# A change to a kernel

A Trainium2 kernel in Tile. Each change is traced through the code before it is run; then its result is given, and at the end why.

## The reference

~~~python
import jax
import jax.numpy as jnp
from jax import lax
import numpy as np
D_MODEL = 1024
BATCH = 1
SEQ = 512
DEPTH = 1
GRID_W = 64
HEAD_DIM = 64
NA_HEADS = 8
NA_WIN_H = 8
NA_WIN_W = 16
GQA_HEADS = 8
GQA_KV_HEADS = 2
Q_BLOCK = 128
ROPE_THETA = 10000.0
PEER_HEADS = 8
PEER_NKEYS = 128
PEER_EXPERTS = PEER_NKEYS * PEER_NKEYS
PEER_QDIM = 256
PEER_HALF = PEER_QDIM // 2
PEER_TOPK = 16
PEER_CHUNK = 128
EPS = 1e-6
NA_WIDTH = NA_HEADS * HEAD_DIM
GQA_Q_WIDTH = GQA_HEADS * HEAD_DIM
GQA_KV_WIDTH = GQA_KV_HEADS * HEAD_DIM
IN_SPLITS = (NA_WIDTH, NA_WIDTH, NA_WIDTH, GQA_Q_WIDTH, GQA_KV_WIDTH, GQA_KV_WIDTH, D_MODEL, D_MODEL)
IN_WIDTH = sum(IN_SPLITS)
IN_SPLIT_POINTS = tuple(int(p) for p in np.cumsum(IN_SPLITS)[:-1])
kernel_name = "hybrid_natten_gqa_peer_encoder"
def rmsnorm(x, g):
    xf = x.astype(jnp.float32)
    y = xf * lax.rsqrt(jnp.mean(xf * xf, axis=-1, keepdims=True) + EPS)
    return (y * g.astype(jnp.float32)).astype(x.dtype)
def neighbourhood_attention(q, k, v, rpb):
    b, s, h, dh = q.shape
    rows = s // GRID_W
    kh = min(NA_WIN_H, rows)
    q = q.reshape(b, rows, GRID_W, h, dh)
    k = k.reshape(b, rows, GRID_W, h, dh)
    v = v.reshape(b, rows, GRID_W, h, dh)
    r = jnp.arange(rows)
    row_start = jnp.clip(r - kh // 2, 0, rows - kh)
    key_rows = row_start[:, None] + jnp.arange(kh)[None, :]
    k_g = k[:, key_rows]
    v_g = v[:, key_rows]
    c = jnp.arange(GRID_W)
    col_start = jnp.clip(c - NA_WIN_W // 2, 0, GRID_W - NA_WIN_W)
    in_win = (c[None, :] >= col_start[:, None]) & (c[None, :] < col_start[:, None] + NA_WIN_W)
    dr = key_rows - r[:, None] + (NA_WIN_H - 1)
    dc = jnp.clip(c[None, :] - c[:, None], -(NA_WIN_W - 1), NA_WIN_W - 1) + (NA_WIN_W - 1)
    bias = rpb[:, dr[:, None, :, None], dc[None, :, None, :]].astype(jnp.float32)
    scores = jnp.einsum("brqhd,brkwhd->bhrqkw", q, k_g).astype(jnp.float32) * (dh ** -0.5) + bias[None]
    scores = jnp.where(in_win[:, None, :], scores, -jnp.inf)
    probs = jax.nn.softmax(scores.reshape(b, h, rows, GRID_W, kh * GRID_W), axis=-1)
    probs = probs.reshape(b, h, rows, GRID_W, kh, GRID_W).astype(v.dtype)
    out = jnp.einsum("bhrqkw,brkwhd->brqhd", probs, v_g)
    return out.reshape(b, s, h * dh)
def _rotate(x, ang):
    half = x.shape[-1] // 2
    x1, x2 = x[..., :half], x[..., half:]
    cos = jnp.cos(ang)[None, :, None, :]
    sin = jnp.sin(ang)[None, :, None, :]
    return jnp.concatenate([x1 * cos - x2 * sin, x2 * cos + x1 * sin], axis=-1)
def axial_rope(x):
    b, s, h, dh = x.shape
    sec = dh // 2
    nf = sec // 2
    t = jnp.arange(s)
    inv = ROPE_THETA ** (-jnp.arange(nf, dtype=jnp.float32) / nf)
    ang_r = (t // GRID_W).astype(jnp.float32)[:, None] * inv[None, :]
    ang_c = (t % GRID_W).astype(jnp.float32)[:, None] * inv[None, :]
    xf = x.astype(jnp.float32)
    out = jnp.concatenate([_rotate(xf[..., :sec], ang_r), _rotate(xf[..., sec:], ang_c)], axis=-1)
    return out.astype(x.dtype)
def gqa_attention(q, k, v):
    b, s, h, dh = q.shape
    hkv = k.shape[2]
    grp = h // hkv
    nblk = s // Q_BLOCK
    qb = q.reshape(b, nblk, Q_BLOCK, hkv, grp, dh).transpose(1, 0, 2, 3, 4, 5)
    scale = dh ** -0.5
    def block(qblk):
        sc = jnp.einsum("bqngd,bknd->bngqk", qblk, k).astype(jnp.float32) * scale
        p = jax.nn.softmax(sc, axis=-1).astype(v.dtype)
        return jnp.einsum("bngqk,bknd->bqngd", p, v)
    out = lax.map(block, qb)
    return out.transpose(1, 0, 2, 3, 4, 5).reshape(b, s, h * dh)
def peer(xn, w_q, sub_keys, u, v):
    b, s, d = xn.shape
    t = b * s
    xt = xn.reshape(t, d)
    q = (xt @ w_q).reshape(t, PEER_HEADS, 2, PEER_HALF)
    sc = jnp.einsum("thpc,hpnc->thpn", q, sub_keys).astype(jnp.float32)
    top_s, top_i = lax.top_k(sc, PEER_TOPK)
    cand_s = (top_s[:, :, 0, :, None] + top_s[:, :, 1, None, :]).reshape(t, PEER_HEADS, PEER_TOPK * PEER_TOPK)
    cand_i = (top_i[:, :, 0, :, None] * PEER_NKEYS + top_i[:, :, 1, None, :]).reshape(t, PEER_HEADS, PEER_TOPK * PEER_TOPK)
    best_s, best_pos = lax.top_k(cand_s, PEER_TOPK)
    idx = jnp.take_along_axis(cand_i, best_pos, axis=-1)
    gate = jax.nn.softmax(best_s, axis=-1)
    nchunk = t // PEER_CHUNK
    x_c = xt.reshape(nchunk, PEER_CHUNK, d)
    i_c = idx.reshape(nchunk, PEER_CHUNK, PEER_HEADS * PEER_TOPK)
    g_c = gate.reshape(nchunk, PEER_CHUNK, PEER_HEADS * PEER_TOPK)
    def chunk(args):
        xc, ic, gc = args
        uc = u[ic]
        act = jnp.einsum("cd,ced->ce", xc, uc).astype(jnp.float32)
        hid = (jax.nn.gelu(act, approximate=False) * gc).astype(xc.dtype)
        return jnp.einsum("ce,ced->cd", hid, v[ic])
    out = lax.map(chunk, (x_c, i_c, g_c))
    return out.reshape(b, s, d)
def setup_inputs(seed: int = 0) -> dict:
    key = jax.random.key(seed)
    ks = jax.random.split(key, 16)
    f32 = jnp.float32
    nrm = lambda k, shape, scale: jax.random.normal(k, shape, f32) * scale
    return {
        "x": nrm(ks[0], (BATCH, SEQ, D_MODEL), 1.0),
        "norm1_g": 1.0 + nrm(ks[1], (DEPTH, D_MODEL), 0.1),
        "w_in": nrm(ks[2], (DEPTH, D_MODEL, IN_WIDTH), D_MODEL ** -0.5),
        "na_rpb": nrm(ks[3], (DEPTH, NA_HEADS, 2 * NA_WIN_H - 1, 2 * NA_WIN_W - 1), 0.5),
        "gqa_q_norm_g": 1.0 + nrm(ks[4], (DEPTH, HEAD_DIM), 0.1),
        "gqa_k_norm_g": 1.0 + nrm(ks[5], (DEPTH, HEAD_DIM), 0.1),
        "w_proj_a": nrm(ks[6], (DEPTH, NA_WIDTH, D_MODEL), NA_WIDTH ** -0.5),
        "w_proj_b": nrm(ks[7], (DEPTH, GQA_Q_WIDTH, D_MODEL), GQA_Q_WIDTH ** -0.5),
        "w_out": nrm(ks[8], (DEPTH, D_MODEL, D_MODEL), D_MODEL ** -0.5),
        "norm2_g": 1.0 + nrm(ks[9], (DEPTH, D_MODEL), 0.1),
        "peer_w_q": nrm(ks[10], (DEPTH, D_MODEL, PEER_HEADS * PEER_QDIM), D_MODEL ** -0.5),
        "peer_sub_keys": nrm(ks[11], (DEPTH, PEER_HEADS, 2, PEER_NKEYS, PEER_HALF), PEER_HALF ** -0.5),
        "peer_u": nrm(ks[12], (DEPTH, PEER_EXPERTS, D_MODEL), D_MODEL ** -0.5),
        "peer_v": nrm(ks[13], (DEPTH, PEER_EXPERTS, D_MODEL), PEER_HEADS ** -0.5),
        "norm_f_g": 1.0 + nrm(ks[14], (D_MODEL,), 0.1),
    }
def reference(x, norm1_g, w_in, na_rpb, gqa_q_norm_g, gqa_k_norm_g, w_proj_a, w_proj_b, w_out,
              norm2_g, peer_w_q, peer_sub_keys, peer_u, peer_v, norm_f_g):
    b, s, _ = x.shape
    for l in range(DEPTH):
        h = rmsnorm(x, norm1_g[l])
        proj = h @ w_in[l]
        qa, ka, va, qb, kb, vb, ga, gb = jnp.split(proj, IN_SPLIT_POINTS, axis=-1)
        ya = neighbourhood_attention(
            qa.reshape(b, s, NA_HEADS, HEAD_DIM),
            ka.reshape(b, s, NA_HEADS, HEAD_DIM),
            va.reshape(b, s, NA_HEADS, HEAD_DIM),
            na_rpb[l])
        qh = axial_rope(rmsnorm(qb.reshape(b, s, GQA_HEADS, HEAD_DIM), gqa_q_norm_g[l]))
        kh = axial_rope(rmsnorm(kb.reshape(b, s, GQA_KV_HEADS, HEAD_DIM), gqa_k_norm_g[l]))
        yb = gqa_attention(qh, kh, vb.reshape(b, s, GQA_KV_HEADS, HEAD_DIM))
        merged = jax.nn.sigmoid(ga) * (ya @ w_proj_a[l]) + jax.nn.sigmoid(gb) * (yb @ w_proj_b[l])
        x = x + merged @ w_out[l]
        x = x + peer(rmsnorm(x, norm2_g[l]), peer_w_q[l], peer_sub_keys[l], peer_u[l], peer_v[l])
    return rmsnorm(x, norm_f_g)
_drawn_inputs = setup_inputs
def setup_inputs(seed=0):
    import zlib
    import numpy as np
    out = dict(_drawn_inputs(seed))
    spreads = {}
    factors = {'gqa_q_norm_g': 4.656, 'gqa_k_norm_g': 4.395}
    for name, (base, spread) in spreads.items():
        noise = np.random.default_rng([zlib.crc32(name.encode()), seed]).standard_normal(out[name].shape)
        drawn = base * np.exp(spread * noise) if base else spread * noise
        out[name] = jnp.asarray(drawn.astype(out[name].dtype))
    for name, factor in factors.items():
        out[name] = (out[name] * factor).astype(out[name].dtype)
    return out
~~~

## The kernel

This version passes the check below. Parts that the changes do not touch are left out, as marked.

~~~python
from contextlib import ExitStack
import numpy as np
import concourse.bass as bass
import concourse.bacc as bacc
import concourse.tile as tile
from concourse import mybir
from concourse.masks import make_identity
from concourse._compat import with_exitstack
F32 = mybir.dt.float32
F32R = mybir.dt.float32r
I32 = mybir.dt.int32
U32 = mybir.dt.uint32
# ... lines 13 to 15 left out
AX = mybir.AxisListType
PSUM = bass.MemoryType.PSUM
DRAM = bass.MemoryType.DRAM
P = 128
S = 512
D = 1024
NT = 4
KD = 8
H = 8
DH = 64
NK = 128
TOPK = 16
EPS = 1e-6
# ... lines 29 to 36 stand in the diff
CAND = ((0, 16), (16, 8), (24, 5), (29, 4), (33, 3))
NCAND = 50
@with_exitstack
def tile_block(ctx, tc, x, out, g1, g2, gfr, gq, gk, w_in, w_a, w_b, w_o, w_q,
               rpb, keys, u_rows, u_blk, v_blk, rope_c, rope_s, mask, iota):
# ... lines 42 to 44 left out
    vec = nc.vector
    pool = nc.gpsimd
    const = ctx.enter_context(tc.tile_pool(name="const", bufs=1))
    wp = ctx.enter_context(tc.tile_pool(name="wp", bufs=4))
    xp = ctx.enter_context(tc.tile_pool(name="xp", bufs=1))
# ... lines 50 to 70 stand in the diff
        act(hi, src, AF.Copy, scale=scale)
        if isinstance(scale, float) and scale == 1.0:
            vec.tensor_tensor(out=lo, in0=src, in1=hi.bitcast(F32), op=ALU.subtract)
        else:
            vec.scalar_tensor_tensor(out=lo, in0=src, scalar=scale, in1=hi.bitcast(F32),
                                     op0=ALU.mult, op1=ALU.subtract)
    def acc3(ps, pairs, pin=False):
# ... lines 78 to 84 left out
    def rstd_of(ss, n, width, p, dst=None):
        m = p.tile([P, n], F32, name="ms")
        vec.tensor_scalar(out=m, in0=ss, scalar1=1.0 / width, scalar2=EPS, op0=ALU.mult, op1=ALU.add)
        r = p.tile([P, n], F32, name="rstd") if dst is None else dst
        t = p.tile([P, n], F32, name="rt")
        act(r, m, AF.Sqrt)
        vec.reciprocal(out=r, in_=r)
        vec.tensor_tensor(out=t, in0=r, in1=r, op=ALU.mult)
        vec.tensor_tensor(out=t, in0=t, in1=m, op=ALU.mult)
        vec.tensor_scalar(out=t, in0=t, scalar1=-0.5, scalar2=1.5, op0=ALU.mult, op1=ALU.add)
        vec.tensor_tensor(out=r, in0=r, in1=t, op=ALU.mult)
        return r
    dp = ctx.enter_context(tc.tile_pool(name="dp", bufs=1, space=DRAM))
    bdram = dp.tile([H, P, 512], F32, name="bdram")
    gdram = dp.tile([P, TD // CH, P * CH], F32, name="gdram")
    def rstd_int(ss, shape, width, p, tag):
        m = p.tile(shape, F32, name="rm" + tag)
        vec.tensor_scalar(out=m, in0=ss, scalar1=1.0 / width, scalar2=EPS, op0=ALU.mult, op1=ALU.add)
        r = p.tile(shape, F32, name="rr" + tag)
        t = p.tile(shape, F32, name="rt" + tag)
        vec.tensor_copy(out=t, in_=m.bitcast(I32))
        vec.tensor_scalar(out=r.bitcast(I32), in0=t, scalar1=-0.5, scalar2=1597463007.0,
                          op0=ALU.mult, op1=ALU.add)
        vec.tensor_scalar(out=m, in0=m, scalar1=-0.5, scalar2=None, op0=ALU.mult)
        for _ in range(4):
            vec.tensor_tensor(out=t, in0=r, in1=r, op=ALU.mult)
            vec.tensor_tensor(out=t, in0=t, in1=m, op=ALU.mult)
            vec.scalar_tensor_tensor(out=r, in0=t, scalar=1.5, in1=r, op0=ALU.add, op1=ALU.mult)
        return r
    x_t = xp.tile([P, NT, D], F32, name="x_t")
    nc.sync.dma_start(x_t[:, 0], x[0:P])
# ... lines 116 to 128 stand in the diff
            for k in range(4):
                nc.tensor.transpose(ps[:, k * P:(k + 1) * P],
                                    src[:, (kk * 4 + k) * P:(kk * 4 + k + 1) * P], ident)
            sl = (slice(None), slice(kk * 4, kk * 4 + 4), slice(tt * P, (tt + 1) * P))
            split(xh[sl], xl[sl], ps.rearrange("p (k t) -> p k t", k=4))
    def proj_T(piece, eng=pool):
        hi, lo = load_split(piece, eng)
        ps = psm.tile([P, S], F32, name="ps_mm")
# ... lines 137 to 144 stand in the diff
            for k in range(KD):
                hi, lo = pieces[k // 4]
                sl = slice((k % 4) * 256, (k % 4 + 1) * 256)
                lh, ll = lhs(k, tt)
# ... lines 149 to 154 stand in the diff
    with ExitStack() as pa:
# ... lines 156 to 199 stand in the diff
            g5 = g.rearrange("p (s h f) -> p s h f", s=2, h=2)
            for hf in range(2):
                for sec in range(2):
                    o = sec * 32 + hf * 16
# ... lines 204 to 217 left out
        def stack_T(stk, dst, tt):
            ps = psa.tile([P, S], F32, name="ps_t")
            for j in range(4):
                nc.tensor.transpose(ps[:, j * P:(j + 1) * P], stk[:, j].bitcast(F32), ident)
            for j in range(4):
# ... lines 223 to 281 stand in the diff
                lhs = qs[h % 4][:, qt * P:(qt + 1) * P]
                mm(ps, lhs, kkh[kv], start=True, stop=False)
                mm(ps, lhs, kkl[kv], start=False, stop=True)
                nm = sm.tile([P, 1], F32, name="nm")
# ... lines 286 to 292 stand in the diff
                vec.reciprocal(out=ri, in_=sm_)
                vec.tensor_scalar(out=pr_, in0=pr_, scalar1=ri, scalar2=None, op0=ALU.mult)
                pt = psa.tile([P, S], F32, name="ps_t")
                for kt in range(NT):
                    nc.tensor.transpose(pt[:, kt * P:(kt + 1) * P], pr_[:, kt * P:(kt + 1) * P], ident)
                split(pth[:, :, q2 * P:(q2 + 1) * P], ptl[:, :, q2 * P:(q2 + 1) * P],
                      pt.rearrange("p (k q) -> p k q", k=NT))
            po = psa.tile([P, S], F32, name="ps_o")
            for kt in range(NT):
# ... lines 302 to 318 stand in the diff
                    pool.tensor_tensor(
                        out=bias[:, hh, kd].rearrange("p (r c) -> p r c", r=8),
                        in0=bv[:, :, off:off + 32],
                        in1=msk[:, kd].rearrange("p (r c) -> p r c", r=8), op=ALU.add)
# ... lines 323 to 341 left out
            for qt in range(NT):
                ws = WSTART[qt]
                ps = psa.tile([P, S], F32, name="ps_s")
                for hh in range(2):
                    lhs = qS[hh][:, qt * P:(qt + 1) * P]
# ... lines 347 to 353 stand in the diff
                    vec.tensor_tensor_reduce(
                        out=sb[:, hh * 256:(hh + 1) * 256].rearrange("p (c r) -> p c r", r=8),
                        in0=ps[:, hh * 256:(hh + 1) * 256].rearrange("p (c r) -> p c r", r=8),
                        in1=bias[:, hh, KIND[qt]].rearrange("p (r c) -> p c r", r=8),
                        scale=1.0, scalar=-3.0e38, op0=ALU.add, op1=ALU.max,
                        accum_out=mx[:, hh:hh + 1])
                vec.tensor_scalar(out=nm, in0=mx, scalar1=-1.0, scalar2=None, op0=ALU.mult)
                for hh in range(2):
                    act(sb[:, hh * 256:(hh + 1) * 256], sb[:, hh * 256:(hh + 1) * 256], AF.Exp,
                        bias=nm[:, hh:hh + 1], accum_out=sums[:, qt, hh:hh + 1])
# ... lines 364 to 370 stand in the diff
                    vec.tensor_copy(out=pts, in_=pt)
                for hh in range(2):
                    for kt in range(2):
# ... lines 374 to 377 left out
                        else:
                            v = vs[:, qt - 1 + kt]
                        hc = (2 * c + hh) * DH
                        mm(po[:, qt * P + hh * DH:qt * P + (hh + 1) * DH],
                           pts[:, (hh * 2 + kt) * P:(hh * 2 + kt + 1) * P], v[:, hc:hc + DH],
# ... lines 383 to 389 stand in the diff
            for tt in range(NT):
# ... lines 391 to 443 stand in the diff
                               wt[1][:, base + k * P:base + (k + 1) * P], y[k][0], y[k][1])
                              for k in range(4)])
# ... lines 446 to 454 stand in the diff
                return mer[k][0][:, tt * P:(tt + 1) * P], mer[k][1][:, tt * P:(tt + 1) * P]
            def emit_x(tt, ps, blk=blk):
                xs = x_t[:, tt, blk * 256:(blk + 1) * 256]
# ... lines 458 to 464 stand in the diff
            r = rstd_of(st, 1, D, sm, rs3 if tt == ND else None)
            xn = pm.tile([P, D], F32, name="xn")
# ... lines 467 to 473 stand in the diff
    codeV = gp.tile([P, P], I32, name="codeV")
    gateG = gp.tile([P, P], F32, name="gateG")
    gelu_bl = []
    def layer1(j, keep, eng, pin=False):
        uh, ul = load_split(u_blk[j], eng)
        ps = psm.tile([P, S], F32, name="ps_mm")
        acc3(ps[:, :TD], [(uh[:, k * P:(k + 1) * P], ul[:, k * P:(k + 1) * P],
                           xh[:, k, :TD], xl[:, k, :TD]) for k in range(KD)], pin)
# ... lines 482 to 493 stand in the diff
        vec.tensor_copy(out=iox, in_=iota_t[:, :NCAND].unsqueeze(2).broadcast_to([P, NCAND, TOPK]))
        def topk(vals, idx, src, w):
            vec.max(out=vals[:, 0:8], in_=src)
            vec.max_index(out=idx[:, 0:8], in_max=vals[:, 0:8], in_values=src)
# ... lines 498 to 512 left out
        def scores(h):
# ... lines 514 to 522 left out
            for t2 in range(2):
                ps = psb.tile([P, S], F32, name="ps_s", bufs=4)
                for z in range(4):
                    tt, half = t2 * 2 + z // 2, z % 2
# ... lines 527 to 531 left out
        def select(sc, n, bvs, cds):
# ... lines 533 to 550 left out
            for z in range(n):
                eq = sp.tile([P, NCAND, TOPK], BF16, name="eq")
                vec.tensor_tensor(out=eq, in0=iox, in1=bf[:, z].unsqueeze(1).broadcast_to([P, NCAND, TOPK]),
                                  op=ALU.is_equal)
                eqc = sp.tile([P, NCAND, TOPK], F32, name="eqc")
                pool.tensor_tensor(out=eqc, in0=eq,
# ... lines 557 to 579 stand in the diff
                if nbl[0] < NB:
                    gelu_bl.append(layer1(nbl[0], blp, eng, pin))
                    nbl[0] += 1
        for h in range(H):
            sc = scores(h)
            select(sc, NT, lambda z: bv[:, z, h], lambda z: codes[:, z, h])
# ... lines 586 to 613 stand in the diff
                t = ch * CH + t4 * 4
                pk = ijg[t // P]
                c = t % P
                oi = stp.tile([P, 4, P], F32, name="oh_i")
                oj = stp.tile([P, 4, P], F32, name="oh_j")
                bc = lambda z: ijb[t // P][:, z, c:c + 4]
# ... lines 620 to 632 stand in the diff
                    bj = stp.tile([P, P, 4], BF16, name="bh_j")
                    vec.tensor_tensor(out=bj, in0=io4, in1=bc(1).unsqueeze(1).broadcast_to([P, P, 4]),
                                      op=ALU.is_equal)
                    act(oj, bj.rearrange("p i t -> p t i"), AF.Copy)
                ps = psb.tile([P, S], F32, name="ps_s", bufs=4)
                for z in range(4):
                    mm(ps[:, z * P:(z + 1) * P], oi[:, z], oj[:, z], start=True, stop=True)
# ... lines 640 to 658 stand in the diff
    yg = gp.tile([P, D], F32, name="yg")
# ... lines 660 to 670 stand in the diff
        hh = dq.tile([P, TD], F32R, name="hh")
        hl = dq.tile([P, TD], F32R, name="hl")
# ... lines 673 to 679 stand in the diff
            for st_, mv in ((hh, vh), (hh, vl), (hl, vh)):
                for hf in range(2):
                    mm(accs[tt][hf], st_[:, ts_], mv[:, hf * S:(hf + 1) * S],
                       start=j == 0 and st_ is hh and mv is vh,
# ... lines 684 to 686 left out
    def gather_u(p):
# ... lines 688 to 692 left out
        vec.scalar_tensor_tensor(out=jk, in0=t, scalar=1.0, in1=xg, op0=ALU.mult, op1=ALU.mult,
                                 accum_out=actg[:, p:p + 1])
# ... lines 695 to 699 left out
        vec.scalar_tensor_tensor(out=yg, in0=t, scalar=hidg[:, p:p + 1], in1=yg, op0=ALU.mult, op1=ALU.add)
    def act_g(b):
        sl = slice(b * 16, (b + 1) * 16)
        act(hidg[:, sl], actg[:, sl], AF.Gelu)
        vec.tensor_tensor(out=hidg[:, sl], in0=hidg[:, sl], in1=gateG[:, sl], op=ALU.mult)
# ... lines 705 to 723 left out
                pv += 1
    while pv < P:
# ... lines 726 to 747 stand in the diff
    inv = (np.float32(10000.0) ** (-np.arange(16, dtype=np.float32) / np.float32(16))).astype(np.float32)
    ar = r.astype(np.float32)[:, None] * inv[None]
# ... lines 750 to 753 left out
    mask = np.zeros((P, 3, 8, 32), np.float32)
    for kd, qt in ((0, 1), (1, 0), (2, 3)):
        qc = qt * 16 + np.arange(P) // 8
        kc = WSTART[qt] // 8 + np.arange(32)
        st = np.clip(qc - 8, 0, 48)
# ... lines 759 to 768 left out
def _arrays(x, norm1_g, w_in, na_rpb, gqa_q_norm_g, gqa_k_norm_g, w_proj_a, w_proj_b, w_out,
# ... lines 770 to 778 left out
    qa, ka, va, qb, kb, vb, ga, gb = np.split(w, np.cumsum([512, 512, 512, 512, 128, 128, 1024])[:], axis=1)
# ... lines 780 to 782 left out
    for nm, w in (("w_a", w_proj_a), ("w_b", w_proj_b)):
# ... lines 784 to 786 left out
    rp = np.asarray(na_rpb)[0]
# ... lines 788 to 812 left out
~~~

## The check

Each version is built for the chip and then run in the instruction-level simulator with its race detector on. The run must end, and the outputs must be finite and agree with the reference within bounds. A version can fail by a data race, a semaphore race, a deadlock, NaN or inf, wrong values, a read of memory that it has not written, or a refusal by the build. The simulator fills memory that was never written with NaN and refuses most reads of bytes that still belong to an earlier tile. Tile gives a tile its slot at its first write; tiles of one tag take their slots in the order in which the code first writes them, while other ready work may be reordered; a deadlock over slots is found when the kernel is built. The race detector takes semaphore waits and drains, with what follows from them, as order. Queue order serves between TensorE's matmuls and transposes, except in the row-tile case below; on another engine it does not order a compute instruction's write after an earlier compute instruction's read, whatever the distance. It also counts as data races, when nothing orders them, two engines on one PSUM bank and 32-partition quadrant, reads included; two matmuls from different row tiles of one tiling mode into one bank and quadrant; and two Pool instructions in which different Q7 cores both read or both write the same 16 partitions, the cores being counted from each operand's start partition. A wait on an engine's compute instruction covers its earlier compute instructions. Most reads of SBUF or PSUM bytes last written under another tensor's name are refused, padding included.

## Change 1, to the kernel above

~~~diff
--- before.py
+++ after.py
@@ -29,8 +29,7 @@
 ND = 3
 TD = ND * P
 NB = 22
-NE = 5
-CH = 16
+CH = 32
 NEG = -1.0e30
 WSTART = (0, 64, 192, 256)
 KIND = (1, 0, 0, 2)
@@ -50,21 +49,22 @@
     psm = ctx.enter_context(tc.tile_pool(name="psm", bufs=2, space=PSUM))
     ident = const.tile([P, P], F32, name="ident")
     make_identity(nc, ident)
+    warm = const.tile([P, 1], F32, name="warm")
+    vec.memset(warm, 1.0)
+    act(warm, warm, AF.Sqrt)
     iota_t = const.tile([P, P], F32, name="iota_t")
     gbuf = const.tile([P, D], F32, name="gbuf")
     def bcast(v, n):
         return bass.AP(tensor=v.tensor, offset=v.offset, ap=[[0, P], [1, n]])
-    wm = [None]
-    def load_split(src, eng=pool, tag=None):
-        raw = wp.tile([P, D], F32, name="raw", bufs=3)
+    def load_split(src, eng=pool, rawp=None):
+        if rawp is None:
+            raw = wp.tile([P, D], F32, name="raw", bufs=3)
+        else:
+            raw = rawp.tile([P, D], F32, name="raw2")
         nc.sync.dma_start(raw, src)
-        if tag:
-            hi = wm[0].tile([P, D], F32R, name="mhi")
-            lo = wm[0].tile([P, D], F32R, name="mlo")
-        else:
-            hi = wp.tile([P, D], F32R, name="whi")
-            lo = wp.tile([P, D], F32R, name="wlo")
+        hi = wp.tile([P, D], F32R, name="whi")
         act(hi, raw, AF.Copy)
+        lo = wp.tile([P, D], F32R, name="wlo")
         eng.tensor_tensor(out=lo, in0=raw, in1=hi.bitcast(F32), op=ALU.subtract)
         return hi, lo
     def split(hi, lo, src, scale=1.0):
@@ -116,13 +116,14 @@
     nc.scalar.dma_start(gbuf, bcast(g1, D))
     for tt in range(1, NT):
         nc.sync.dma_start(x_t[:, tt], x[tt * P:(tt + 1) * P])
+    xh = xp.tile([P, KD, S], F32R, name="xh")
+    xl = xp.tile([P, KD, S], F32R, name="xl")
+    kv_w = [load_split(w_in[28], vec), load_split(w_in[29], pool)]
     nc.sync.dma_start(iota_t, iota)
     for cq in range(16):
-        pool.dma_start(out=bdram[:, cq * 8:(cq + 1) * 8, :496],
-                       in_=bass.AP(tensor=rpb.tensor, offset=rpb.offset + 1 + cq,
-                                   ap=[[960, H], [64, 8], [1, 496]]))
-    xh = xp.tile([P, KD, S], F32R, name="xh")
-    xl = xp.tile([P, KD, S], F32R, name="xl")
+        nc.sync.dma_start(out=bdram[:, cq * 8:(cq + 1) * 8, :496],
+                          in_=bass.AP(tensor=rpb.tensor, offset=rpb.offset + 1 + cq,
+                                      ap=[[960, H], [64, 8], [1, 496]]))
     def to_T(src, tt, pst):
         for kk in range(2):
             ps = pst.tile([P, S], F32, name="ps_t")
@@ -137,8 +138,7 @@
         acc3(ps, [(hi[:, k * P:(k + 1) * P], lo[:, k * P:(k + 1) * P], xh[:, k], xl[:, k])
                   for k in range(KD)])
         return ps
-    def proj_N(piece0, piece1, lhs, emit, engs=(pool, pool)):
-        pieces = [load_split(piece0, engs[0]), load_split(piece1, engs[1])]
+    def proj_N(pieces, lhs, emit):
         for tt in range(NT):
             ps = psm.tile([P, S], F32, name="ps_mm")
             pairs = []
@@ -149,6 +149,8 @@
                 pairs.append((lh, ll, hi[:, sl], lo[:, sl]))
             acc3(ps[:, :256], pairs)
             emit(tt, ps[:, :256])
+    def pair(w, i):
+        return [load_split(w[i], vec), load_split(w[i + 1], pool)]
     def x_lhs(k, tt):
         return xh[:, k, tt * P:(tt + 1) * P], xl[:, k, tt * P:(tt + 1) * P]
     rs3 = const.tile([P, 1], F32, name="rs3")
@@ -156,44 +158,38 @@
         psa = pa.enter_context(tc.tile_pool(name="psa", bufs=2, space=PSUM))
         sm = pa.enter_context(tc.tile_pool(name="sm", bufs=4))
         yv = x_t.rearrange("p a (b s) -> p (a b) s", b=2)
-        ep = pa.enter_context(tc.tile_pool(name="ep", bufs=NE))
-        sq0 = wp.tile([P, D], F32, name="raw", bufs=3)
         for tt in range(NT):
             ss = sm.tile([P, 1], F32, name="ss1")
-            act(sq0, x_t[:, tt], AF.Square, accum_out=ss)
+            act(xl[:, 2 * tt:2 * tt + 2].rearrange("p a b -> p (a b)"), x_t[:, tt], AF.Square, accum_out=ss)
             rs = rstd_of(ss, 1, D, sm)
             vec.scalar_tensor_tensor(out=x_t[:, tt], in0=x_t[:, tt], scalar=rs, in1=gbuf,
                                      op0=ALU.mult, op1=ALU.mult)
             to_T(x_t[:, tt], tt, psa)
         nc.sync.dma_start(gbuf, bcast(g2, D))
-        pt_ = pa.enter_context(ExitStack())
-        c2 = pt_.enter_context(tc.tile_pool(name="c2", bufs=15))
-        vap = pt_.enter_context(tc.tile_pool(name="vap", bufs=1))
-        rp = pt_.enter_context(tc.tile_pool(name="rp", bufs=1))
-        pw = pt_.enter_context(tc.tile_pool(name="pw", bufs=2))
-        def t2k(dt):
-            t = c2.tile([P, S], F32, name="c2t")
-            return t.bitcast(dt) if dt != F32 else t
-        va = vap.tile([P, NT, S], F32, name="va")
-        vs = vap.tile([P, NT - 1, S], F32, name="vs")
-        vb = vap.tile([P, NT, 2, P], F32R, name="vb")
-        msk = vap.tile([P, 3, 256], F32, name="msk")
-        nc.sync.dma_start(msk, mask)
-        kkh = [t2k(F32R) for _ in range(2)]
-        kkl = [t2k(F32R) for _ in range(2)]
-        trig = pw.tile([P, S], F32, name="prob", bufs=3)
+        pg_ = pa.enter_context(ExitStack())
+        gqp = pg_.enter_context(tc.tile_pool(name="gqp", bufs=1, side="right"))
+        pn_ = pa.enter_context(ExitStack())
+        nap = pn_.enter_context(tc.tile_pool(name="nap", bufs=1))
+        vb = gqp.tile([P, NT, 2, P], F32R, name="vb")
+        kkh = [gqp.tile([P, S], F32R, name="kkh%d" % i) for i in range(2)]
+        kkl = [gqp.tile([P, S], F32R, name="kkl%d" % i) for i in range(2)]
+        va = nap.tile([P, NT, S], F32, name="va")
+        vs = nap.tile([P, NT - 1, S], F32, name="vs")
+        msk = nap.tile([P, 3, 256], F32, name="msk")
+        trig = gqp.tile([P, S], F32, name="prob", bufs=3)
         cs = trig[:, :256].rearrange("p (t d) -> p t d", t=NT)
         sn = trig[:, 256:].rearrange("p (t d) -> p t d", t=NT)
         nc.sync.dma_start(cs, rope_c)
         nc.sync.dma_start(sn, rope_s)
-        gqt = rp.tile([P, DH], F32, name="gqt")
+        gqt = gqp.tile([P, DH], F32, name="gqt")
         nc.sync.dma_start(gqt, bcast(gq, DH))
-        gkt = rp.tile([P, DH], F32, name="gkt")
+        gkt = gqp.tile([P, DH], F32, name="gkt")
         nc.sync.dma_start(gkt, bcast(gk, DH))
+        nc.sync.dma_start(msk, mask)
         tab = {}
         for nm, g, sc in (("q", gqt, 0.125), ("k", gkt, 1.0)):
-            gc = rp.tile([P, NT, DH], F32, name="gc_" + nm)
-            gs = rp.tile([P, NT, DH], F32, name="gs_" + nm)
+            gc = gqp.tile([P, NT, DH], F32, name="gc_" + nm)
+            gs = gqp.tile([P, NT, DH], F32, name="gs_" + nm)
             vec.scalar_tensor_tensor(out=gc, in0=cs, scalar=sc,
                                      in1=g.unsqueeze(1).broadcast_to([P, NT, DH]),
                                      op0=ALU.mult, op1=ALU.mult)
@@ -223,59 +219,59 @@
                 act(dst[j][:, tt * P:(tt + 1) * P], ps[:, j * P:(j + 1) * P], AF.Copy)
         h3 = lambda t, n: t.rearrange("p (h d) -> p h d", h=n)
         ssk = sm.tile([P, NT, 2], F32, name="ssk")
-        kraw = pw.tile([P, S], F32, name="npt")
+        kraw = gqp.tile([P, NT, 256], F32R, name="pth", bufs=2).bitcast(F32).rearrange("p k q -> p (k q)")[:, :S]
         def emit_kv(tt, ps):
-            sq = rp.tile([P, 256], F32, name="t2")
+            sq = gqp.tile([P, 256], F32, name="t2")
             act(kraw[:, tt * P:(tt + 1) * P], ps[:, :P], AF.Copy)
             vec.tensor_tensor(out=sq[:, :P], in0=kraw[:, tt * P:(tt + 1) * P],
                               in1=kraw[:, tt * P:(tt + 1) * P], op=ALU.mult)
             vec.tensor_reduce(out=ssk[:, tt], in_=h3(sq[:, :P], 2), axis=AX.X, op=ALU.add)
             split(vb[:, tt, :, :DH], vb[:, tt, :, DH:], h3(ps[:, P:], 2))
-        proj_N(w_in[28], w_in[29], x_lhs, emit_kv, (vec, pool))
+        proj_N(kv_w, x_lhs, emit_kv)
         def finish_k():
             rk = rstd_int(ssk, [P, NT, 2], DH, sm, "k")
             k8 = h3(kraw, NT * 2)
             vec.tensor_tensor(out=k8, in0=k8, in1=rk.rearrange("p t h -> p (t h)").unsqueeze(2).broadcast_to([P, NT * 2, DH]),
                               op=ALU.mult)
             for tt in range(NT):
-                t1 = rp.tile([P, 256], F32, name="t1")
-                t2 = rp.tile([P, 256], F32, name="t2")
+                t1 = gqp.tile([P, 256], F32, name="t1")
+                t2 = gqp.tile([P, 256], F32, name="t2")
                 kr = h3(t1[:, :P], 2)
                 rope(kr, h3(t2[:, :P], 2), k8[:, tt * 2:tt * 2 + 2], 2, tab["k"][0][:, tt], tab["k"][1][:, tt])
-                kst = rp.tile([P, 4, 2, DH], F32R, name="qst")
+                kst = gqp.tile([P, 4, 2, DH], F32R, name="qst")
                 for z in range(2):
                     act(kst[:, 0:2, z], kr, AF.Copy)
                     vec.tensor_tensor(out=kst[:, 2:4, z], in0=kr, in1=kst[:, 0:2, 0].bitcast(F32),
                                       op=ALU.subtract)
                 stack_T(kst.rearrange("p a b d -> p a (b d)"), kkh + kkl, tt)
         def q_block(blk):
-            qs = [t2k(F32R) for _ in range(4)]
+            qs = [gqp.tile([P, S], F32R, name="qs", bufs=7) for _ in range(4)]
             ssq = sm.tile([P, NT, 4], F32, name="ssq")
             def emit_q(tt, ps):
-                sq = rp.tile([P, 256], F32, name="t2")
+                sq = gqp.tile([P, 256], F32, name="t2")
                 act(sq, ps, AF.Square)
                 vec.tensor_reduce(out=ssq[:, tt], in_=h3(sq, 4), axis=AX.X, op=ALU.add)
-                t1 = rp.tile([P, 256], F32, name="t1")
-                t2 = rp.tile([P, 256], F32, name="t2")
+                t1 = gqp.tile([P, 256], F32, name="t1")
+                t2 = gqp.tile([P, 256], F32, name="t2")
                 qr = h3(t1, 4)
                 rope(qr, h3(t2, 4), h3(ps, 4), 4, tab["q"][0][:, tt], tab["q"][1][:, tt])
-                qst = rp.tile([P, 4, 2, DH], F32R, name="qst")
+                qst = gqp.tile([P, 4, 2, DH], F32R, name="qst")
                 split(qst[:, :, 0], qst[:, :, 1], qr)
                 stack_T(qst.rearrange("p a b d -> p a (b d)"), qs, tt)
-            proj_N(w_in[24 + 2 * blk], w_in[25 + 2 * blk], x_lhs, emit_q, (vec, pool))
+            proj_N(pair(w_in, 24 + 2 * blk), x_lhs, emit_q)
             return qs, rstd_int(ssq, [P, NT, 4], DH, sm, "q")
         def v_block(blk):
             def emit_va(tt, ps):
                 act(va[:, tt, blk * 256:(blk + 1) * 256], ps, AF.Copy)
-            proj_N(w_in[30 + 2 * blk], w_in[31 + 2 * blk], x_lhs, emit_va, (vec, pool))
+            proj_N(pair(w_in, 30 + 2 * blk), x_lhs, emit_va)
         def v_shift():
             for s in range(NT - 1):
                 nc.sync.dma_start(vs[0:64, s], va[64:128, s])
                 nc.sync.dma_start(vs[64:128, s], va[0:64, s + 1])
         def gqa(qs, rq, h, half, yT):
             kv = h // 4
-            pth = pw.tile([P, NT, 256], F32R, name="pth")
-            ptl = pw.tile([P, NT, 256], F32R, name="ptl")
+            pth = gqp.tile([P, NT, 256], F32R, name="pth", bufs=2)
+            ptl = gqp.tile([P, NT, 256], F32R, name="ptl", bufs=2)
             for q2 in range(2):
                 qt = half * 2 + q2
                 ps = psa.tile([P, S], F32, name="ps_s")
@@ -286,7 +282,7 @@
                 rqs = rq[:, qt, h % 4:h % 4 + 1]
                 vec.tensor_reduce(out=nm, in_=ps, axis=AX.X, op=ALU.max, negate=True)
                 vec.tensor_tensor(out=nm, in0=nm, in1=rqs, op=ALU.mult)
-                pr_ = pw.tile([P, S], F32, name="prob", bufs=3)
+                pr_ = gqp.tile([P, S], F32, name="prob", bufs=3)
                 sm_ = sm.tile([P, 1], F32, name="sums")
                 act(pr_, ps, AF.Exp, bias=nm, scale=rqs, accum_out=sm_)
                 ri = sm.tile([P, 1], F32, name="ri")
@@ -302,17 +298,17 @@
                 mm(po[:, :256], vb[:, kt, kv], pth[:, kt], start=kt == 0, stop=False)
                 mm(po[:, :256], vb[:, kt, kv], ptl[:, kt], start=False, stop=kt == NT - 1)
             a = (h % 2) * 64
-            tmp = pw.tile([P, 256], F32, name="otmp")
+            tmp = gqp.tile([P, 256], F32, name="otmp", bufs=2)
             act(tmp[a:a + 64], po[64 - a:128 - a, :256], AF.Copy)
             vec.tensor_tensor(out=yT[a:a + 64, half * 256:(half + 1) * 256],
                               in0=po[a:a + 64, :256], in1=tmp[a:a + 64], op=ALU.add)
         def natten(c):
-            qS = [t2k(F32R) for _ in range(2)]
-            kh = [t2k(F32R) for _ in range(2)]
-            kl = [t2k(F32R) for _ in range(2)]
-            bias = pw.tile([P, 2, 3, 256], F32, name="bias", bufs=1)
+            qS = [nap.tile([P, S], F32R, name="nqk", bufs=8) for _ in range(2)]
+            kh = [nap.tile([P, S], F32R, name="nqk", bufs=8) for _ in range(2)]
+            kl = [nap.tile([P, S], F32R, name="nqk", bufs=8) for _ in range(2)]
+            bias = nap.tile([P, 2, 3, 256], F32, name="bias", bufs=1)
             for hh in range(2):
-                braw = pw.tile([P, 8, 48], F32, name="braw", bufs=1)
+                braw = nap.tile([P, 8, 48], F32, name="braw", bufs=1)
                 nc.sync.dma_start(braw, bdram[2 * c + hh].rearrange("q (r c) -> q r c", r=8)[:, :, :48])
                 bv = braw[:, ::-1, ::-1]
                 for kd, off in ((0, 8), (1, 16), (2, 0)):
@@ -347,7 +343,7 @@
                     o = ps[:, hh * 256:(hh + 1) * 256]
                     mm(o, lhs, kh[hh][:, ws:ws + 256], start=True, stop=False)
                     mm(o, lhs, kl[hh][:, ws:ws + 256], start=False, stop=True)
-                sb = pw.tile([P, S], F32, name="prob", bufs=3)
+                sb = gqp.tile([P, S], F32, name="prob", bufs=3)
                 mx = sm.tile([P, 2], F32, name="nmx")
                 nm = sm.tile([P, 2], F32, name="nnm")
                 for hh in range(2):
@@ -364,7 +360,7 @@
                 pt = psa.tile([P, S], F32, name="ps_t")
                 for j in range(4):
                     nc.tensor.transpose(pt[:, j * P:(j + 1) * P], sb[:, j * P:(j + 1) * P], ident)
-                pts = pw.tile([P, S], F32, name="npt")
+                pts = nap.tile([P, S], F32, name="npt", bufs=2)
                 if qt % 2:
                     act(pts, pt, AF.Copy)
                 else:
@@ -383,7 +379,7 @@
                            start=kt == 0, stop=kt == 1)
             ri = sm.tile([P, NT, 2], F32, name="nri")
             vec.reciprocal(out=ri, in_=sums)
-            yn = pw.tile([P, NT, 2, DH], F32, name="yn", bufs=1)
+            yn = nap.tile([P, NT, 2, DH], F32, name="yn", bufs=1)
             vec.tensor_tensor(out=yn, in0=po.rearrange("p (t h d) -> p t h d", t=NT, h=2),
                               in1=ri.unsqueeze(3).broadcast_to([P, NT, 2, DH]), op=ALU.mult)
             pt = psa.tile([P, S], F32, name="ps_t")
@@ -391,53 +387,53 @@
                 nc.tensor.transpose(pt[:, tt * P:(tt + 1) * P],
                                     yn[:, tt].rearrange("p h d -> p (h d)"), ident)
             act(yv[:, c], pt, AF.Copy)
+        for blk in range(2):
+            v_block(blk)
+        v_shift()
+        natten(0)
+        finish_k()
+        natten(1)
+        qr0 = q_block(0)
+        natten(2)
+        natten(3)
+        pn_.close()
+        ys = pa.enter_context(tc.tile_pool(name="ys", bufs=8, reuse_waits="tile"))
+        ep = pa.enter_context(tc.tile_pool(name="ep", bufs=16, reuse_waits="tile"))
         gate_e = {}
         def gate_proj(gi, c):
             ps = proj_T(w_in[8 + gi * 8 + c])
             e = ep.tile([P, S], F32, name="esig")
             act(e, ps, AF.Copy)
             gate_e[gi, c] = e
-        qs, rq = q_block(0)
-        finish_k()
-        for blk in range(2):
-            v_block(blk)
-        v_shift()
-        for c in range(4):
-            natten(c)
-            if c == 2:
-                qs, rq = q_block(1)
-            for h in (2 * c, 2 * c + 1):
-                for half in range(2):
-                    gqa(qs, rq, h, half, yv[:, 4 + c])
-        for z in range(NE):
-            gate_proj(z % 2, z // 2)
-        pt_.close()
-        c3 = pa.enter_context(tc.tile_pool(name="c3", bufs=32))
-        pm = pa.enter_context(tc.tile_pool(name="pm", bufs=2))
-        wm[0] = pa.enter_context(tc.tile_pool(name="wm", bufs=3))
-        def hilo():
-            hi = c3.tile([P, S], F32R, name="c3t")
-            lo = c3.tile([P, S], F32R, name="c3t")
+        def hilo(p, src):
+            hi = p.tile([P, S], F32R, name="c3t")
+            lo = p.tile([P, S], F32R, name="c3t")
+            split(hi, lo, src)
             return hi, lo
-        ya, yb = [], []
-        for c in range(8):
-            hi, lo = hilo()
-            split(hi, lo, yv[:, c])
-            (ya if c < 4 else yb).append((hi, lo))
+        ya = [hilo(ys, yv[:, c]) for c in range(4)]
+        for h in range(8):
+            if h == 2:
+                qr1 = q_block(1)
+            for half in range(2):
+                gqa(*(qr0 if h < 4 else qr1), h, half, yv[:, 4 + h // 2])
+            gate_proj(0, h)
+            gate_proj(1, h)
+        pg_.close()
+        c3 = pa.enter_context(tc.tile_pool(name="c3", bufs=24, reuse_waits="tile"))
+        pm = pa.enter_context(tc.tile_pool(name="pm", bufs=2, reuse_waits="tile"))
+        yb = [hilo(c3, yv[:, 4 + c]) for c in range(4)]
         for tt in range(NT):
             nc.sync.dma_start(x_t[:, tt], x[tt * P:(tt + 1) * P])
         mer = []
         for c2_ in range(4):
-            wa = load_split(w_a[c2_], pool, "m")
-            wb = load_split(w_b[c2_], pool, "m")
+            wa = load_split(w_a[c2_], vec)
+            wb = load_split(w_b[c2_], pool)
             for cc in range(2):
                 c = c2_ * 2 + cc
                 m = []
                 for gi, (wt, y) in enumerate(((wa, ya), (wb, yb))):
-                    if (gi, c) not in gate_e:
-                        gate_proj(gi, c)
                     e = gate_e[gi, c]
-                    act(e, e, AF.Sigmoid)
+                    tc.keep_in_program_order(act(e, e, AF.Sigmoid))
                     pp = psa.tile([P, S], F32, name="ps_o")
                     base = cc * 512
                     acc3(pp, [(wt[0][:, base + k * P:base + (k + 1) * P],
@@ -446,9 +442,7 @@
                     vec.tensor_tensor(out=e, in0=e, in1=pp, op=ALU.mult)
                     m.append(e)
                 vec.tensor_tensor(out=m[0], in0=m[0], in1=m[1], op=ALU.add)
-                hi, lo = hilo()
-                split(hi, lo, m[0])
-                mer.append((hi, lo))
+                mer.append(hilo(c3, m[0]))
         ss2 = sm.tile([P, NT, 4], F32, name="ss2")
         for blk in range(4):
             def m_lhs(k, tt):
@@ -458,7 +452,7 @@
                 vec.tensor_tensor(out=xs, in0=xs, in1=ps, op=ALU.add)
                 sq = pm.tile([P, 256], F32, name="otmp", bufs=1)
                 act(sq, xs, AF.Square, accum_out=ss2[:, tt, blk:blk + 1])
-            proj_N(w_o[2 * blk], w_o[2 * blk + 1], m_lhs, emit_x, (vec, pool))
+            proj_N(pair(w_o, 2 * blk), m_lhs, emit_x)
         for tt in range(NT):
             st = sm.tile([P, 1], F32, name="ss1")
             vec.tensor_reduce(out=st, in_=ss2[:, tt], axis=AX.X, op=ALU.add)
@@ -467,7 +461,7 @@
             vec.scalar_tensor_tensor(out=xn, in0=x_t[:, tt], scalar=r, in1=gbuf,
                                      op0=ALU.mult, op1=ALU.mult)
             to_T(xn, tt, psa)
-    gp = ctx.enter_context(tc.tile_pool(name="gp", bufs=1))
+    gp = ctx.enter_context(tc.tile_pool(name="gp", bufs=1, reuse_waits="tile"))
     xg = gp.tile([P, D], F32, name="xg")
     vec.scalar_tensor_tensor(out=xg, in0=x_t[:, ND], scalar=rs3, in1=gbuf, op0=ALU.mult, op1=ALU.mult)
     codeU = gp.tile([P, P], I32, name="codeU")
@@ -482,12 +476,12 @@
         ge = keep.tile([P, TD], F32, name="ge")
         act(ge, ps[:, :TD], AF.Gelu)
         return ge
-    blp = ctx.enter_context(tc.tile_pool(name="blp", bufs=NB))
+    blp = ctx.enter_context(tc.tile_pool(name="blp", bufs=NB, reuse_waits="tile"))
     with ExitStack() as pb:
-        psb = pb.enter_context(tc.tile_pool(name="psb", bufs=2, space=PSUM))
-        s1p = pb.enter_context(tc.tile_pool(name="s1p", bufs=1))
+        psb = pb.enter_context(tc.tile_pool(name="psb", bufs=2, space=PSUM, reuse_waits="tile"))
+        s1p = pb.enter_context(tc.tile_pool(name="s1p", bufs=1, reuse_waits="tile"))
         pq = pb.enter_context(ExitStack())
-        sp = pq.enter_context(tc.tile_pool(name="sp", bufs=2))
+        sp = pq.enter_context(tc.tile_pool(name="sp", bufs=2, reuse_waits="tile"))
         bv = s1p.tile([P, NT, H, TOPK], F32, name="bv")
         codes = s1p.tile([P, NT, H, TOPK], F32, name="codes")
         iox = s1p.tile([P, NCAND, TOPK], BF16, name="iox")
@@ -557,23 +551,6 @@
                                    in1=ccode[:, z].unsqueeze(2).broadcast_to([P, NCAND, TOPK]),
                                    op=ALU.mult)
                 vec.tensor_reduce(out=cds(z), in_=eqc.rearrange("p n k -> p k n"), axis=AX.X, op=ALU.add)
-        def gates(tt, dst):
-            g = dst.rearrange("p (h k) -> p h k", h=H)
-            vec.tensor_tensor(out=g, in0=bv[:, tt], in1=bv[:, tt, :, 0:1].broadcast_to([P, H, TOPK]),
-                              op=ALU.subtract)
-            act(dst, dst, AF.Exp)
-            s = s1p.tile([P, H], F32, name="gsum", bufs=2)
-            vec.tensor_reduce(out=s, in_=g, axis=AX.X, op=ALU.add)
-            vec.reciprocal(out=s, in_=s)
-            vec.tensor_tensor(out=g, in0=g, in1=s.unsqueeze(2).broadcast_to([P, H, TOPK]), op=ALU.mult)
-        def codes_of(tt):
-            ci = s1p.tile([P, P], I32, name="ci", bufs=1)
-            vec.tensor_copy(out=ci, in_=codes[:, tt].rearrange("p h k -> p (h k)"))
-            ii = s1p.tile([P, P], I32, name="ii", bufs=1)
-            vec.tensor_scalar(out=ii, in0=ci, scalar1=7, scalar2=None, op0=ALU.logical_shift_right)
-            jj = s1p.tile([P, P], I32, name="jj", bufs=1)
-            vec.tensor_scalar(out=jj, in0=ci, scalar1=127, scalar2=None, op0=ALU.bitwise_and)
-            return ci, ii, jj
         nbl = [0]
         def backlog(n, eng=vec, pin=False):
             for _ in range(n):
@@ -586,28 +563,44 @@
             if h:
                 backlog(1, pool)
         backlog(5, pool)
-        pq.close()
+        gt = s1p.tile([P, NT, P], F32, name="gt")
+        g4 = gt.rearrange("p t (h k) -> p (t h) k", k=TOPK)
+        b4 = bv.rearrange("p t h k -> p (t h) k")
+        vec.tensor_tensor(out=g4, in0=b4, in1=b4[:, :, 0:1].broadcast_to([P, NT * H, TOPK]), op=ALU.subtract)
+        act(gt, gt, AF.Exp)
+        gsum = sp.tile([P, NT * H], F32, name="gsum", bufs=1)
+        vec.tensor_reduce(out=gsum, in_=g4, axis=AX.X, op=ALU.add)
+        vec.reciprocal(out=gsum, in_=gsum)
+        vec.tensor_tensor(out=g4, in0=g4, in1=gsum.unsqueeze(2).broadcast_to([P, NT * H, TOPK]), op=ALU.mult)
+        ci = sp.tile([P, NT, P], I32, name="ci", bufs=1)
+        ii = sp.tile([P, NT, P], I32, name="ii", bufs=1)
+        jj = sp.tile([P, NT, P], I32, name="jj", bufs=1)
+        fi = sp.tile([P, ND, P], F32, name="fi", bufs=1)
+        fj = sp.tile([P, ND, P], F32, name="fj", bufs=1)
+        vec.tensor_copy(out=ci, in_=codes.rearrange("p t h k -> p t (h k)"))
+        vec.tensor_scalar(out=ii, in0=ci, scalar1=7, scalar2=None, op0=ALU.logical_shift_right)
+        vec.tensor_scalar(out=jj, in0=ci, scalar1=127, scalar2=None, op0=ALU.bitwise_and)
+        vec.tensor_copy(out=fi, in_=ii[:, :ND])
+        vec.tensor_copy(out=fj, in_=jj[:, :ND])
         ijg, ijb = [], []
-        io4 = s1p.tile([P, P, 4], BF16, name="io4")
-        vec.tensor_copy(out=io4, in_=iota_t.unsqueeze(2).broadcast_to([P, P, 4]))
         for tt in range(ND):
-            gt = s1p.tile([P, P], F32, name="gt", bufs=2)
-            gates(tt, gt)
-            ci, ii, jj = codes_of(tt)
-            fi = s1p.tile([P, P], F32, name="fi", bufs=1)
-            vec.tensor_copy(out=fi, in_=ii)
-            fj = s1p.tile([P, P], F32, name="fj", bufs=1)
-            vec.tensor_copy(out=fj, in_=jj)
             ps = psb.tile([P, S], F32, name="ps_t")
-            for z, src in enumerate((fi, fj, gt)):
+            for z, src in enumerate((fi[:, tt], fj[:, tt], gt[:, tt])):
                 nc.tensor.transpose(ps[:, z * P:(z + 1) * P], src, ident)
+            pb_ = s1p.tile([P, 2, P], BF16, name="pkb", bufs=3)
+            vec.tensor_copy(out=pb_, in_=ps[:, :2 * P].rearrange("p (z t) -> p z t", z=2))
+            ijb.append(pb_)
             pk = s1p.tile([P, P], F32, name="pk", bufs=3)
             vec.tensor_copy(out=pk, in_=ps[:, 2 * P:3 * P])
             ijg.append(pk)
-            pb_ = s1p.tile([P, 2, P], BF16, name="pkb", bufs=3)
-            vec.tensor_copy(out=pb_, in_=ps[:, :2 * P].rearrange("p (z t) -> p z t", z=2))
-            ijb.append(pb_)
-        stp = pb.enter_context(tc.tile_pool(name="stp", bufs=3))
+        vec.tensor_copy(out=codeU, in_=ci[:, ND])
+        vec.tensor_copy(out=gateG, in_=gt[:, ND])
+        vec.tensor_scalar(out=jj[:, ND], in0=jj[:, ND], scalar1=7, scalar2=None, op0=ALU.logical_shift_left)
+        vec.tensor_tensor(out=codeV, in0=ii[:, ND], in1=jj[:, ND], op=ALU.add)
+        pq.close()
+        io4 = s1p.tile([P, P, 4], BF16, name="io4")
+        vec.tensor_copy(out=io4, in_=iota_t.unsqueeze(2).broadcast_to([P, P, 4]))
+        stp = pb.enter_context(tc.tile_pool(name="stp", bufs=3, reuse_waits="tile"))
         for ch in range(TD // CH):
             stg = stp.tile([P, P, CH], F32, name="stg", bufs=2)
             for t4 in range(CH // 4):
@@ -620,13 +613,13 @@
                 bi = stp.tile([P, P, 4], BF16, name="bh_i")
                 vec.tensor_tensor(out=bi, in0=io4, in1=bc(0).unsqueeze(1).broadcast_to([P, P, 4]),
                                   op=ALU.is_equal)
-                if t4 % 4 == 3:
+                if t4 == 7:
                     for z in range(4):
                         act(oi[:, z], bi[:, :, z], AF.Copy, scale=pk[:, c + z:c + z + 1])
                 else:
                     pool.tensor_tensor(out=oi, in0=bi.rearrange("p i t -> p t i"),
                                        in1=pk[:, c:c + 4].unsqueeze(2).broadcast_to([P, 4, P]), op=ALU.mult)
-                if t4 % 2:
+                if t4 % 3:
                     vec.tensor_tensor(out=oj, in0=iota_t.unsqueeze(1).broadcast_to([P, 4, P]),
                                       in1=bc(1).unsqueeze(2).broadcast_to([P, 4, P]), op=ALU.is_equal)
                 else:
@@ -640,19 +633,14 @@
                 act(stg[:, :, t4 * 4:t4 * 4 + 4].rearrange("p j t -> p t j"),
                     ps.rearrange("p (t j) -> p t j", t=4), AF.Copy)
             nc.sync.dma_start(gdram[:, ch], stg.rearrange("p j t -> p (j t)"))
-            if ch % 4 == 3:
+            if ch % 2:
                 backlog(1)
-        gates(ND, gateG)
-        ci, ii, jj = codes_of(ND)
-        vec.tensor_copy(out=codeU, in_=ci)
-        vec.tensor_scalar(out=jj, in0=jj, scalar1=7, scalar2=None, op0=ALU.logical_shift_left)
-        vec.tensor_tensor(out=codeV, in0=ii, in1=jj, op=ALU.add)
         backlog(NB, vec, True)
-    psd = ctx.enter_context(tc.tile_pool(name="psd", bufs=1, space=PSUM))
+    psd = ctx.enter_context(tc.tile_pool(name="psd", bufs=1, space=PSUM, reuse_waits="tile"))
     pd = ctx.enter_context(ExitStack())
-    gq_ = pd.enter_context(tc.tile_pool(name="gq_", bufs=2))
-    dq = pd.enter_context(tc.tile_pool(name="dq", bufs=2))
-    gat = pd.enter_context(tc.tile_pool(name="gat", bufs=3))
+    gq_ = pd.enter_context(tc.tile_pool(name="gq_", bufs=2, reuse_waits="tile"))
+    dq = pd.enter_context(tc.tile_pool(name="dq", bufs=2, reuse_waits="tile"))
+    gat = pd.enter_context(tc.tile_pool(name="gat", bufs=3, reuse_waits="tile"))
     accs = [[psd.tile([P, S], F32, name="acc%d%d" % (tt, hf)) for hf in range(2)] for tt in range(ND)]
     actg = gp.tile([P, P], F32, name="actg")
     hidg = gp.tile([P, P], F32, name="hidg")
@@ -660,11 +648,11 @@
     vec.tensor_copy(out=yg, in_=x_t[:, ND])
     gtile = [None]
     def hidden(j, ge):
-        if j % 8 == 0:
-            g = gq_.tile([P, TD // CH, 8 * CH], F32, name="gtl")
-            nc.sync.dma_start(g, gdram[:, :, j * CH:(j + 8) * CH])
+        if j % 4 == 0:
+            g = gq_.tile([P, TD // CH, 4 * CH], F32, name="gtl", bufs=3)
+            nc.sync.dma_start(g, gdram[:, :, j * CH:(j + 4) * CH])
             gtile[0] = g
-        gj = gtile[0][:, :, (j % 8) * CH:(j % 8 + 1) * CH]
+        gj = gtile[0][:, :, (j % 4) * CH:(j % 4 + 1) * CH]
         hd = dq.tile([P, TD], F32, name="hd")
         vec.tensor_tensor(out=hd.rearrange("p (c t) -> p c t", t=CH),
                           in0=ge.rearrange("p (c t) -> p c t", t=CH), in1=gj, op=ALU.mult)
@@ -673,7 +661,7 @@
         split(hh, hl, hd)
         return hh, hl
     def layer2(j, hid):
-        vh, vl = load_split(v_blk[j])
+        vh, vl = load_split(v_blk[j], pool, dq)
         hh, hl = hid
         for tt in range(ND):
             ts_ = slice(tt * P, (tt + 1) * P)
@@ -726,22 +714,25 @@
         gather_v(pv)
         pv += 1
     pd.close()
-    fin = ctx.enter_context(tc.tile_pool(name="fin", bufs=2))
+    fin = ctx.enter_context(tc.tile_pool(name="fin", bufs=3, reuse_waits="tile"))
     nc.sync.dma_start(gbuf, bcast(gfr, D))
-    for tt in range(NT):
-        if tt < ND:
-            y = fin.tile([P, D], F32, name="fy")
-            for hf in range(2):
-                vec.tensor_tensor(out=y[:, hf * S:(hf + 1) * S], in0=x_t[:, tt, hf * S:(hf + 1) * S],
-                                  in1=accs[tt][hf], op=ALU.add)
-        else:
-            y = yg
-        o = fin.tile([P, D], F32, name="fo")
-        s = fin.tile([P, 1], F32, name="fs")
-        act(o, y, AF.Square, accum_out=s)
-        r = rstd_of(s, 1, D, fin)
-        vec.scalar_tensor_tensor(out=o, in0=y, scalar=r, in1=gbuf, op0=ALU.mult, op1=ALU.mult)
-        nc.sync.dma_start(out[tt * P:(tt + 1) * P], o)
+    for tt in (3, 0, 1, 2):
+        y = yg if tt == ND else fin.tile([P, D], F32, name="fy")
+        o = fin.tile([P, D], F32, name="fo", bufs=4)
+        s = fin.tile([P, 2], F32, name="fs")
+        st = fin.tile([P, 1], F32, name="ft")
+        for hf in range(2):
+            sl = slice(hf * S, (hf + 1) * S)
+            if tt < ND:
+                vec.tensor_tensor(out=y[:, sl], in0=x_t[:, tt, sl], in1=accs[tt][hf], op=ALU.add)
+            act(o[:, sl], y[:, sl], AF.Square, accum_out=s[:, hf:hf + 1])
+        vec.tensor_tensor(out=st, in0=s[:, 0:1], in1=s[:, 1:2], op=ALU.add)
+        r = rstd_of(st, 1, D, fin)
+        for hf in range(2):
+            sl = slice(hf * S, (hf + 1) * S)
+            vec.scalar_tensor_tensor(out=o[:, sl], in0=y[:, sl], scalar=r, in1=gbuf[:, sl],
+                                     op0=ALU.mult, op1=ALU.mult)
+            nc.sync.dma_start(out[tt * P:(tt + 1) * P, sl], o[:, sl])
 def _consts():
     t = np.arange(S)
     r, c = t % 8, t // 8
~~~

### Trace

1. Hunks, in order.
- Constants: `CH` goes 16 to 32, `NE` is dropped.
- `warm` tile and an early `AF.Sqrt`.
- `load_split` takes a raw pool instead of `tag`.
- `kv_w` is loaded early. The `bdram` writes move from the Pool queue to sync. `xh` and `xl` are made earlier.
- `proj_N` takes ready pieces, and `pair` is new.
- The `Square` scratch changes from a `raw` tile to slices of `xl`.
- Attention pools become `gqp` (right side) and `nap`; `kraw` borrows tag `pth`; `qs` has 7 slots and `nqk` has 8.
- The order becomes all natten first, then gqa with sixteen gate projections. `ys`, `ep`, `c3` and `pm` are resized.
- `keep_in_program_order` and `reuse_waits="tile"` appear.
- PEER gates and codes are batched over `NT`; the `pk` and `pkb` order changes.
- One-hot staging uses `CH` 32; `gtl` is reshaped; `raw2` comes from `dq`.
- The final norm runs in halves, tile 3 first.

2. `warm`: `vec.memset(warm, 1.0)` writes it before `act(warm, warm, AF.Sqrt)` reads it. [P,1] in SBUF is legal for both engines. Closed.

3. `load_split`: hi is written by the copy, lo by the subtract, with `whi` and `wlo` at 4 slots each. `kv_w` takes two of each before the x work, and its `raw` tiles are consumed by the same calls. Nothing emitted later is needed to release them before `proj_N(kv_w, ...)`. No slot cycle. The `bdram` writes keep destination, source and range; only the issuer changes. Each names `[8 queries, 496]` per head, and the later read takes `[:, :, :48]` of an r stride of 62 (496/8), inside 496. Closed.

4. The scratch: `act(xl[:, 2 * tt:2 * tt + 2].rearrange("p a b -> p (a b)"), x_t[:, tt], AF.Square, accum_out=ss)`. The shape fits: 2 x 512 = 1024 = D. Do these bytes hold anything live? `to_T` writes `split(xh[sl], xl[sl], ...)` with `sl = (slice(None), slice(kk * 4, kk * 4 + 4), slice(tt * P, (tt + 1) * P))`, so each tt fills a column band across all eight k, whereas the scratch fills whole k rows across all 512 columns. By hand:
- tt=0: squares in `xl[:, 0:2, 0:512]`. `to_T` then writes `xl[:, 0:8, 0:128]`. Good so far.
- tt=1: squares in `xl[:, 2:4, 0:512]`. Columns 0:128 of k=2,3 held token tile 0's residuals; they now hold squares of x tile 1. `to_T` rewrites only columns 128:256.
- tt=2: squares in `xl[:, 4:6]`, destroying columns 0:256 of k=4,5.
- tt=3: squares in `xl[:, 6:8]`, destroying columns 0:384 of k=6,7. `to_T` restores only 384:512.

5. Could scheduling save it? The later Square and the earlier split both write `xl`, and the dependencies tracked from program order keep write after write, so the Square lands last on every schedule. Is anything rewritten before use? The next reader is `proj_N(kv_w, x_lhs, emit_kv)`, where `x_lhs` returns `xl[:, k, tt * P:(tt + 1) * P]`. No printed line between them rewrites `xl`; the loop body ends with `to_T` for its own tt.

6. Size of the damage. For token tile 0, k=2..7 carry x squared (about 1 to 10) where residuals of tiny relative size belong. The three-product scheme adds w_hi times xl. With w near 1/32 and 768 bad features of rms about 1.7, the added term has rms about sqrt(768)/32 x 1.7 = 1.5, against a projection of rms about 1. Tile 1 has k=4..7 bad, tile 2 has k=6,7 bad, and tile 3 is clean. Keys and values of the bad tokens reach every query through attention as well. The body of `acc3` is left out, but `proj_T` passes xl as the fourth member of each pair, as in the `layer1` call, and `proj_N` passes it as the second. All values are finite: squares are bounded, and the exps subtract a maximum.

7. Was `xl` never-written memory anywhere? Every column is written by a `to_T`, so no NaN arises there.

8. Slots. `qs`: block 0 takes 4 of 7, and block 1 at `h == 2` needs a fourth, the slot of `qs[0]`, whose last reads belong to h=0, already emitted. `nqk`: six per natten out of 8, earlier ones released by their finished call. `kraw` shares `pth` (2 slots), and its last reader is `finish_k`, before any gqa. `ep` holds exactly 16 gates, `ys` 8, and `c3` 8 + 16 = 24. No cycle.

9. Space in the gqa phase, in bytes: const 5184, wp 45056, xp 49152, sm about 3200, gqp 59904, ys 16384, ep 32768; sum 211648, under about 212,800. The same count for the passing code's attention phase is 212128, so the new peak is lower. The natten phase gives 5184 + 45056 + 49152 + 3200 + 59904 + 47616 = 210112. `pg_.close()` frees the right side before `c3` opens; the merge phase is also 210112.

10. Staging: 384/32 = 12 chunks, `t4` runs 0..7, and `c + 4` stays at or below 128. `gdram[:, ch]` takes 128 x 32 = 4096 values, and `gtl` reads columns j*32 to (j+4)*32, matching `(j t)`. The backlog fires at 6 odd chunks. `ci`, `ii` and `jj` are read for `codeU` and `codeV` before `pq.close()`. PSUM: psm 2 + psb 2 + 4 = 8 banks, later 2 + 6 = 8.

11. Final norm: both halves of `s` are written before the add, and `yg` exists before the loop. Each half of `o` is squared scratch and then rewritten before its DMA. Closed. The effect of `reuse_waits="tile"` and `keep_in_program_order` is not printed; no fault is rested on them.

12. Weighing: the overwrite of `xl` in step 4 is certain on every schedule, ordered and finite, so neither the race detector nor the NaN fill should object. The remaining risks, builder options and slot reuse, are only possible. The forecast is that the run ends with finite outputs far from the reference.

Verdict before the run: it gives wrong values (chance of passing: 3 in 100).

### Result

The version gave wrong values.

~~~text
output 0 (1, 512, 1024): relative error 7.822e-01 (under 2e-2 is asked for); farthest at (0, 262, 374): 2.7879786491394043 for -1.8439011573791504
~~~

## Trying a fix

Step 4 found this fault. The relative error of 7.822e-01 is its overwritten `xl` residuals. The scratch needs bytes outside live `xl`, and a `raw` slot has them at no extra space.

~~~diff
--- before.py
+++ after.py
@@ -159,7 +159,8 @@
         sm = pa.enter_context(tc.tile_pool(name="sm", bufs=4))
         yv = x_t.rearrange("p a (b s) -> p (a b) s", b=2)
+        sq0 = wp.tile([P, D], F32, name="raw", bufs=3)
         for tt in range(NT):
             ss = sm.tile([P, 1], F32, name="ss1")
-            act(xl[:, 2 * tt:2 * tt + 2].rearrange("p a b -> p (a b)"), x_t[:, tt], AF.Square, accum_out=ss)
+            act(sq0, x_t[:, tt], AF.Square, accum_out=ss)
             rs = rstd_of(ss, 1, D, sm)
             vec.scalar_tensor_tensor(out=x_t[:, tt], in0=x_t[:, tt], scalar=rs, in1=gbuf,
~~~

With the squares in `sq0`, only `to_T` writes `xl`, each tile in its own columns. `kv_w` takes two of the three `raw` slots first and `sq0` the third, so there is no slot cycle and no added space; its last use precedes later loads' need for it. The remaining risk is a second fault masked by the large error, perhaps in the batched PEER codes or the staging, but these recount correctly. Chance of passing: 89 in 100.

The patched version passed the check.

The run confirms that moving the squares out of `xl` is enough for this check; the patched version was not run on a chip. It does not test the change's other hunks one by one. The patch cures the fault. It gives up only the scratch in `xl`: a `raw` slot stays taken through the norm loop. The columns of `xl` that the same trip's `to_T` fills would be another place, untried.

## Why change 1 failed

The deciding rule is the code's indexing: a tile's bytes may serve as scratch only where the same trip's `to_T` rewrites them or nothing live is stored. Tile's ordering keeps the overwrite in program order, so it is no race. Before the change the loop squared into `sq0`, a separate tile, and only `accum_out=ss` was wanted. A chip would execute the same ordered overwrite and give wrong values too (not run).

The trace in hindsight. Step 4 decided it, by running the four trips and comparing row scratch with column bands; step 5 closed rescue by ordering and step 6 sized the damage. One number in step 3 is false: "an r stride of 62 (496/8)". `bdram` is `[H, P, 512]` and is rearranged with `r=8`, so the stride is 64; the last read ends at 7 x 64 + 48 = 496, so its conclusion stands. Step 1 also says that `ys`, `ep`, `c3` and `pm` are resized: only `ep` (5 to 16) and `c3` (32 to 24) are, while `ys` is new and `pm` keeps `bufs=2`; nothing rests on it. Step 6's range for the squares, "about 1 to 10", is false: `x` is drawn from a unit normal, so about two thirds of its squares are below 1. The rms of about 1.7 that the step computes with is right. Step 9's `sm` size rests partly on left-out lines. The patched version passed and differs only in the scratch, so the doubts about `reuse_waits="tile"`, `keep_in_program_order`, slots and space are settled for this check.

To carry over. When a change turns a live buffer into scratch for an unwanted output inside a loop, compare the scratch slice with the slices that earlier trips have already filled, axis by axis, and find the next reader.
